# A change to a kernel

A Trainium2 kernel in raw Bass. Each change is traced through the code before it is run; then its result is given, and at the end why.

## The inputs

From the reference program:

~~~python
D_MODEL = 1024
BATCH = 1
SEQ = 256
DEPTH = 2
RMS_EPS = 1e-6
MIX_W = D_MODEL
A_HEADS = 4
A_HEAD_K = 128
A_HEAD_V = MIX_W // 2 // A_HEADS
A_KW = A_HEADS * A_HEAD_K
A_W = A_HEADS * A_HEAD_V
HGRN_CHUNK = 64
B_GROUPS = 4
B_W = MIX_W // 2
B_GROUP_DIM = B_W // B_GROUPS
GMLP_CHUNK = 128
EVEN_IN = 2 * A_KW + 2 * A_W + 2 * B_W
C_HEADS = 4
Q_LORA = 256
KV_LORA = 128
C_NOPE = 128
C_ROPE = 64
C_QK = C_NOPE + C_ROPE
C_V = MIX_W // 2 // C_HEADS
C_W = C_HEADS * C_V
ROPE_THETA = 10000.0
ATTN_Q_BLOCK = 128
D_HEADS = 4
D_HEAD_DIM = MIX_W // 2 // D_HEADS
D_W = D_HEADS * D_HEAD_DIM
MOBA_BLOCK = 256
MOBA_TOPK = 3
MOBA_Q_CHUNK = 64
ODD_IN = Q_LORA + KV_LORA + C_ROPE + 3 * D_W
PEER_HEADS = 8
PEER_N_KEYS = 128
PEER_N_EXPERTS = PEER_N_KEYS * PEER_N_KEYS
PEER_TOPK = 16
PEER_HALF = 128
PEER_QDIM = 2 * PEER_HALF
PEER_CHUNK = 128
GRID_W = 64
CTX_LEN = 256
N_MOD = 9
D_FF = 2816
A_HEADS_2 = 8
A_KV_HEADS = 2
A_HEAD_DIM = 64
WINDOW = 128
BLOCK = WINDOW
B_HEADS = 4
def setup_inputs(seed=0):
    out = dict(first_inputs(seed))
    for name, value in second_inputs(seed + 1).items():
        if name != "x":
            out[name + "_2"] = value
    return out
def setup_inputs(seed=0):
    import zlib
    import numpy as np
    out = dict(_drawn_inputs(seed))
    spreads = {}
    factors = {'l1_mla_cq_norm': 3.58,
     'l1_mla_q_norm': 3.876,
     'l1_mla_k_norm': 3.538,
     'l1_moba_q_norm': 4.386,
     'l1_moba_k_norm': 3.733,
     'b_mod_2': 5.022,
     'norm_g_2': 2.901,
     'w_a2_f_2': 3.355,
     'b_a_f_2': 8.0,
     'w_a2_b_2': 4.105,
     'b_a_b_2': 8.0,
     'sink_2': 64.0,
     'gla_g_2': 8.0,
     'pool_scale_2': 2.729}
    for name, (base, spread) in spreads.items():
        noise = np.random.default_rng([zlib.crc32(name.encode()), seed]).standard_normal(out[name].shape)
        drawn = base * np.exp(spread * noise) if base else spread * noise
        out[name] = jnp.asarray(drawn.astype(out[name].dtype))
    for name, factor in factors.items():
        out[name] = (out[name] * factor).astype(out[name].dtype)
    return out
~~~

## The kernel

This version passes the check below. Parts that the changes do not touch are left out, as marked.

~~~python
import math
from contextlib import ExitStack, contextmanager
import numpy as np
import concourse.bass as bass
from concourse import mybir
F32 = mybir.dt.float32
I32 = mybir.dt.int32
U32 = mybir.dt.uint32
F32R = mybir.dt.float32r
ALU = mybir.AluOpType
ACT = mybir.ActivationFunctionType
AX_X = mybir.AxisListType.X
P = 128
D = 1024
DC = D // P
T = 256
# ... lines 17 to 20 left out
PH, NK, PK = 8, 128, 16
HP = 2 * PH
TOKS = 4
RAWS = 4
AH, HC, NL = 4, 8, 5
CH, NOPE, ROPE = 4, 128, 64
QK = NOPE + ROPE
FF = 2816
FT = FF // P
NMOD = 9
MT = NMOD * D // P
BC = 64
NBC = T // BC
WH, WD, WG = 8, 64, 2
# ... lines 35 to 48 left out
ROW_AT, NROW = {}, 0
# ... lines 50 to 52 left out
UNIT = 1024
# ... lines 54 to 69 left out
class Stage:
# ... lines 71 to 74 left out
    def ps(self, name, shape):
        return self.ctx.enter_context(self.nc.psum_tensor(f"{self.name}_{name}", shape, F32))
    def sem(self, name):
        self.n_sems += 1
        return self.ctx.enter_context(
            self.nc.semaphore(f"{self.name}_{name}", STAGE_SEM + self.n_sems - 1))
# ... lines 81 to 83 left out
        st = Stage(nc, ctx, name)
# ... lines 85 to 88 left out
        self.eng, self.sem, self.n = eng, sem, 0
# ... lines 90 to 95 left out
def setup(nc, keep, dram, K):
# ... lines 97 to 102 left out
    K.x = sb("x_stream", [P, DC, T])
    K.xp = sb("x_normed", [P, 2, DC, T], F32R)
    K.cols = sb("cols", [P, NCOL])
    K.ones = sb("ones", [P, P])
    K.ident = sb("ident", [P, P])
    K.iota = sb("iota", [P, P])
    K.eps = sb("eps", [P, 1])
    K.lb = sb("lower_bound", [P, AH])
    K.nlb = sb("one_less_lower_bound", [P, AH])
    K.mod = [sb(f"mod{n}", [P, MT, 2 - n]) for n in range(2)]
    K.inv_freq = sb("inv_freq", [P, 32])
    K.cos, K.sin = sb("cos", [P, TT, 32]), sb("sin", [P, TT, 32])
    if (taken + MOVED) % LINE:
        sb("setup_end", [P, (LINE - (taken + MOVED) % LINE) // 4])
    K.col = lambda name: K.cols[:, COL_AT[name][0]:COL_AT[name][1]]
    K.row = lambda name: K.rows[:, ROW_AT[name][0]:ROW_AT[name][1]]
    with stage(nc, "setup") as st:
# ... lines 120 to 132 left out
        def _(sp):
            sp.dma_start(K.cols[:], dram["cols"]).then_inc(cols_in, 16)
            sp.dma_start(K.x[:], dram["x"]).then_inc(x_in, 16)
            at = ROW_AT["inv_freq"]
            sp.dma_start(K.inv_freq[:], dram["rows"][at[0]:at[1]].partition_broadcast(P)).then_inc(freq_in, 16)
# ... lines 138 to 176 left out
def keep_awake(pe, K, out, times):
    for _ in range(times):
        pe.matmul(out, K.ident[:], K.ident[:], start=True, stop=True, skip_group_check=True)
class Norm:
    late = False
    def __init__(self, st, K, tag, src, gain, shift=None, width=D, pair=None, raw=None, total=None,
                 all_vector=False):
        self.K, self.src, self.gain, self.shift, self.width = K, src, gain, shift, width
# ... lines 185 to 195 left out
        bank = st.ps(f"{tag}_total", [P, 512]) if total is None else total
# ... lines 197 to 229 left out
    def scalar_to(self, act, end):
        for c in range(self.scalar_at, end):
# ... lines 232 to 238 left out
            ins.then_inc(self.cut, 1)
# ... lines 240 to 247 left out
    def vector_to(self, dve, end):
        for c in range(self.vector_at, end):
            self.vector_scale(dve, min(c + 3, self.chunks))
            shift = 0.0 if self.shift is None else self.shift[:, c:c + 1]
            if self.pair is not None:
                if c % 2 and not self.all_vector:
                    continue
                dve.wait_ge(self.cut, c + 1)
# ... lines 256 to 262 left out
    def gpsimd(self, pool):
        for c in range(1, self.chunks, 2):
            pool.wait_ge(self.cut, c + 1)
            cut_lo(pool, self.pair[:, 1, c], self.sq[:, c], self.pair[:, 0, c]).then_inc(self.done_p, 1)
    def wait_high(self, eng, c):
        eng.wait_ge(self.cut, c + 1)
# ... lines 269 to 277 left out
        self.K, self.sq, self.sums, self.out, self.n = K, sq, sums, out, sq.shape[1] // P
# ... lines 279 to 301 left out
class Cut:
    late = False
    def __init__(self, st, tag, v, pair):
        self.v, self.pair, self.chunks = v, pair, v.shape[1]
        self.cut, self.done_v, self.done_p = (st.sem(f"{tag}_{x}") for x in ("cut", "done_v", "done_p"))
# ... lines 307 to 319 left out
    def scalar_to(self, act, end):
        for c in range(self.scalar_at, end):
            cut_hi(act, self.pair[:, 0, c], self.v[:, c]).then_inc(self.cut, 1)
        self.scalar_at = max(self.scalar_at, end)
    def vector_to(self, dve, end):
        for c in range(self.vector_at, end):
            if c % 2 == 0:
                dve.wait_ge(self.cut, c + 1)
                cut_lo(dve, self.pair[:, 1, c], self.v[:, c], self.pair[:, 0, c]).then_inc(self.done_v, 1)
        self.vector_at = max(self.vector_at, end)
    def gpsimd(self, pool):
        for c in range(1, self.chunks, 2):
            pool.wait_ge(self.cut, c + 1)
# ... lines 333 to 338 left out
        self.func, self.gate, self.src = func, gate, src
class Units:
    RAWS = 6
    def __init__(self, ring, blocks):
        self.ring, self.blocks, self.units, self.last_of = ring, blocks, [], []
# ... lines 344 to 366 left out
def project(nc, K, name, blocks, sources=lambda st: (), loads=(), ahead=None, beside=None):
    raws, pairs = Units.RAWS, 3
    with stage(nc, name) as st:
        loaded = [st.sem(f"loaded{s}") for s in range(raws)]
        cut, ready, product, evacuated, hi_out = (
            st.sem(x) for x in ("cut", "ready", "product", "evacuated", "hi_out"))
# ... lines 373 to 375 left out
        hi = st.sb("hi", [P, pairs, UNIT], F32R)
        lo = st.sb("lo", [P, pairs, UNIT], F32R)
        acc = st.ps("acc", [P, 2, 2 * 512])
# ... lines 379 to 444 left out
        def _(pool):
            pool.wait_ge(cut, 1)
            cut_lo(pool, view(lo[:, 0], 0)[0], view(raw[:, 0], 0)[0], view(hi[:, 0], 0)[0]).then_inc(ready_0, 1)
# ... lines 448 to 450 left out
        def _(act):
# ... lines 452 to 466 left out
            for n in range(len(units)):
# ... lines 468 to 471 left out
                cut_hi(act, view(hi[:, n % pairs], n)[0], view(raw[:, n % raws], n)[0]).then_inc(cut, 1)
# ... lines 473 to 485 left out
        def _(dve):
# ... lines 487 to 503 left out
            for n in range(len(units)):
                if n:
                    dve.wait_ge(cut, n + 1)
                    cut_lo(dve, view(lo[:, n % pairs], n)[0], view(raw[:, n % raws], n)[0],
                           view(hi[:, n % pairs], n)[0]).then_inc(ready, 1)
# ... lines 509 to 517 left out
def residual_units(K, ring, w, gate=None):
    return Units(ring, [Proj(w, n * 512, 512, K.xp[:], "+", K.x[:, 4 * n:4 * n + 4],
                   gate=None if gate is None else gate[:, 4 * n:4 * n + 4]) for n in range(2)])
# ... lines 521 to 529 left out
        K.rows = sb("hg_rows", [P, NROW])
# ... lines 531 to 543 left out
def hgrn(nc, K, q, f, v, og, mix, gmlp, next_units):
    LEVELS = NL - 1
    with stage(nc, "hgrn") as st:
# ... lines 547 to 549 left out
        across, out_sum, squared, gated_o = (st.sem(x) for x in ("across", "out_sum", "squared", "gated_o"))
# ... lines 551 to 564 left out
        gated = st.sb("gated", [P, AH, T])
        a_ps = st.ps("a", [P, AH, T])
        o_ps = st.ps("o", [P, AH, T])
# ... lines 568 to 697 left out
        def _(pe):
# ... lines 699 to 709 left out
            def level(n):
# ... lines 711 to 715 left out
                for h in range(AH):
                    for t in range(TT):
                        ts = slice(t * P, (t + 1) * P)
                        at = (h * TT + t) * P
# ... lines 720 to 745 left out
            mm.then_inc(out_sum, 1)
# ... lines 747 to 751 left out
        def _(act):
# ... lines 753 to 769 left out
            act.wait_ge(out_sum, 1)
            act.activation(sq[:], o_ps[:], ACT.Square).then_inc(squared, 1)
# ... lines 772 to 775 left out
        self.K, self.dram, self.u, self.gv, self.mix = K, dram, u, gv, mix
# ... lines 777 to 794 left out
        chain = Chain(dve, self.v_step)
# ... lines 796 to 816 left out
def peer(nc, K, dram, layer, beside):
    name = f"peer{layer}"
    with ExitStack() as keep:
        raw = tile_in_lines(nc, keep, f"{name}_raw", [P, RAWS, D])
        ring = tile_in_lines(nc, keep, f"{name}_ring", [P, RAWS, D])
# ... lines 822 to 833 left out
def peer_scores(nc, name, keys, q, ring, down, raw, beside):
    with stage(nc, f"{name}_s") as st:
# ... lines 836 to 838 left out
        acc = st.ps("acc", [P, 4, 4, NK])
# ... lines 840 to 849 left out
        def _(pe):
            for n in range(TT * 4):
# ... lines 852 to 854 left out
                for j in range(4):
                    hp, ts = 4 * b + j, slice(t * P, (t + 1) * P)
                    mm = pe.matmul(acc[:, n % 4, j], q[:, hp, ts], keys[:, hp], start=True, stop=True)
                mm.then_inc(product, 1)
        @block.scalar
        def _(act):
            for n in range(TT * 4):
                t, b = divmod(n, 4)
                act.wait_ge(product, n + 1)
                act.activation(s[:, t, 4 * b:4 * b + 4], acc[:, n % 4], ACT.Copy).then_inc(copied, 1)
# ... lines 865 to 868 left out
def peer_experts(nc, K, name, layer, dram, raw, ring):
    down, up, w_mod = dram[f"l{layer}_down"], dram[f"l{layer}_up"], dram["w_mod"][layer]
    BODIES = NK // RAWS
    NC = 2 - layer
    mod = K.mod[layer]
    BOTH = 5 * DC if NC == 2 else 0
    NS, EXP_AT, TURN_AT, TURNED_AT, ROUTE_AT, DIRECT = 48, 48, 52, 56, 60, 56
    TAIL = 88
    RING, G_RING = 4, 2
    BATCHES = T // TOKS
# ... lines 879 to 885 stand in the diff
        mod_in = [st.sem(f"mod_in{i}") for i in range(len(MOD_SLOTS))]
        cond_in, silued, mod_sum = (st.sem(x) for x in ("cond_in", "silued", "mod_sum"))
        hi_down, lo_pool, lo_vector, product, gelued, used, ones = (
            st.sem(x) for x in ("hi_down", "lo_pool", "lo_vector", "product", "gelued", "used", "ones"))
# ... lines 890 to 896 stand in the diff
        choice = st.sb("choice", [P, 3, T])
        dens = st.sb("dens", [P, 2, TT * PH])
        den, rden = dens[:, 0], dens[:, 1]
        tail = h[:, TAIL:].rearrange("p a t -> p (a t)")
        at = 0
        def part(size):
            nonlocal at
            at += size
            return tail[:, at - size:at]
        s = key_scores(ring)
# ... lines 907 to 909 left out
        idx = part(HP * PK).bitcast(U32).rearrange("p (a k) -> p a k", k=PK)
        idxf = part(HP * PK).rearrange("p (a k) -> p a k", k=PK)
        pos, half = (part(PH * PK).bitcast(U32).rearrange("p (h k) -> p h k", k=PK) for _ in range(2))
        halff = part(PH * PK).rearrange("p (h k) -> p h k", k=PK)
        pick = choice[:, 0:2].rearrange("p n (t e) -> p n t e", t=TT)
# ... lines 915 to 924 stand in the diff
        block = st.ctx.enter_context(nc.Block())
        def conditions(tile):
            return 2 if tile < BOTH else 1
        def products_before(tile):
            return tile + min(tile, BOTH)
        parts = [(tile, c) for tile in range(MT) for c in range(conditions(tile))]
        def up_parts(n):
            return [x for i, x in enumerate(parts) if MOD_FROM + i * (NK - MOD_FROM - 2) // len(parts) == n]
# ... lines 933 to 937 left out
        def top16(dve, chain, src, rows, values, indices):
            for first in (0, 8):
                for r in range(rows):
                    ins = dve.max(values[:, r, first:first + 8], src[:, r])
                chain(ins)
                for r in range(rows):
                    ins = dve.max_index(indices[:, r, first:first + 8], values[:, r, first:first + 8], src[:, r])
                chain(ins)
                if first == 0:
# ... lines 947 to 950 left out
        def _(sp):
            def load_mod(tile):
                slot = tile % len(MOD_SLOTS)
                if tile >= len(MOD_SLOTS):
                    sp.wait_ge(mod_sum, products_before(tile - len(MOD_SLOTS) + 1))
                sp.dma_start(ring[:, MOD_SLOTS[slot]], w_mod[tile]).then_inc(mod_in[slot], 16)
            def load_up(n):
                if n >= RAWS:
                    sp.wait_ge(lo_up, n - RAWS + 1)
                sp.dma_start(raw[:, n % RAWS], up[:, n]).then_inc(up_in[n % RAWS], 16)
            for n in range(NK - RAWS):
                wait_lo_down(sp, n)
                sp.dma_start(raw[:, n % RAWS], down[n + RAWS]).then_inc(down_in[n % RAWS], 16)
            for n in range(RAWS):
                wait_lo_down(sp, NK - RAWS + n)
                load_up(n)
                if n == 0:
                    sp.wait_ge(routed, BATCHES)
                    sp.dma_start(ring[:, 2:2 + NC], dram["cond"][0:NC].partition_broadcast(P)).then_inc(cond_in, 16)
            for tile in range(2):
# ... lines 971 to 977 stand in the diff
                    if c == conditions(tile) - 1 and tile + len(MOD_SLOTS) < MT:
                        load_mod(tile + len(MOD_SLOTS))
        @block.tensor
        def _(pe):
            def score(n, k, lo_sem, before, freed=None, freed_before=0):
# ... lines 983 to 986 left out
                for c in range(DC):
                    w = hi[:, k % 2, c * P:(c + 1) * P]
                    pe.matmul(out, w, K.xp[:, 0, c], start=c == 0, stop=False)
                    pe.matmul(out, w, K.xp[:, 1, c], start=False, stop=False)
                pe.wait_ge(lo_sem, n + (1 - before))
                for c in range(DC):
                    mm = pe.matmul(out, lo[:, k % 2, c * P:(c + 1) * P], K.xp[:, 0, c], start=False, stop=c == DC - 1)
# ... lines 994 to 996 left out
            with pe.Fori(1, NS // RAWS) as i:
# ... lines 998 to 1011 left out
            def route(b, k, first=False):
                pe.wait_ge(hot_w, b + 1)
                if not first:
# ... lines 1015 to 1019 left out
            for k in range(RING):
                score(ROUTE_AT + k, k, lo_vector, NS, used, DIRECT)
                route(k, k, k < G_RING)
            with pe.Fori(1, BATCHES // RING) as i:
                for k in range(RING):
                    score(i * RING + (k + ROUTE_AT), k, lo_vector, NS, used, DIRECT)
# ... lines 1026 to 1055 stand in the diff
                if not preloaded:
                    act.wait_ge(down_in[k], i * 16)
                if not first:
                    act.wait_ge(product, i * RAWS + k - 1)
                cut_hi(act, hi[:, k % 2], raw[:, k]).then_inc(hi_down, 1)
            def gelu(n, k):
                act.activation(h[:, bass.ds(n, 1), :], s_banks[k].unsqueeze(1), ACT.Gelu_apprx_tanh)\
# ... lines 1063 to 1065 left out
            def weigh_hot(b, k):
                act.wait_ge(hot, b + 1)
                for a in range(TOKS):
                    ins = act.activation(hots[k][:, 0, a], hots[k][:, 0, a], ACT.Copy,
                                         scale=choice[:, 2, bass.ds(b * TOKS + a, 1)])
# ... lines 1071 to 1075 left out
            with act.Fori(1, EXP_AT // RAWS) as i:
# ... lines 1077 to 1092 left out
            with act.Fori(0, BATCHES // RING - 1) as i:
# ... lines 1094 to 1097 left out
            for n in range(ROUTE_END - RING, NK):
# ... lines 1099 to 1102 left out
            def cut_up_raw(i, k):
                act.wait_ge(up_in[k], i * 16 + 16)
                cut_hi(act, hi[:, k % 2], raw[:, k]).then_inc(hi_up, 1)
            def cut_h(n, k):
                cut_hi(act, h_hi[:, k % 2:k % 2 + 1], h[:, bass.ds(n, 1), :]).then_inc(hi_h, 1)
            act.wait_ge(product, NK - 1)
            gelu_in_place((NK - 2) % RAWS)
            cut_up_raw(0, 0)
            act.wait_ge(product, NK)
            gelu_in_place((NK - 1) % RAWS)
            act.wait_ge(weighted, BATCHES)
            cut_h(0, 0)
            cut_up_raw(0, 1)
            cut_h(1, 1)
            for k in range(2, RAWS):
# ... lines 1118 to 1127 stand in the diff
                    cut_up_raw(i, k)
        @block.gpsimd
        def _(pool):
            def low_down(i, k):
                pool.wait_ge(hi_down, i * RAWS + k + 1)
                cut_lo(pool, lo[:, k % 2], raw[:, k], hi[:, k % 2]).then_inc(lo_pool, 1)
            with pool.Fori(0, NS // RAWS) as i:
# ... lines 1135 to 1137 left out
            for a in range(DIRECT, NK, 18):
                ins = pool.memset(h[:, a:a + 18], 1.0)
            ins.then_inc(ones, 1)
            with pool.Fori(0, BODIES) as i:
                for k in range(RAWS):
                    n = i * RAWS + k
                    pool.wait_ge(hi_h, n + 1)
                    cut_lo(pool, h_lo[:, k % 2:k % 2 + 1], h[:, bass.ds(n, 1), :], h_hi[:, k % 2:k % 2 + 1])\
                        .then_inc(lo_h, 1)
        @block.vector
        def _(dve):
# ... lines 1149 to 1179 left out
            def low_down(n):
                dve.wait_ge(hi_down, n + 1)
                cut_lo(dve, lo[:, n % 2], raw[:, n % RAWS], hi[:, n % 2]).then_inc(lo_vector, 1)
# ... lines 1183 to 1188 left out
            def make_hots(b):
                both = [P, 2, TOKS, P]
                if b >= RING:
                    dve.wait_ge(routed, b - RING + 1)
                dve.tensor_tensor(hots[b % RING], K.iota[:].unsqueeze(1).unsqueeze(1).to_broadcast(both),
                                  choice[:, 0:2, b * TOKS:(b + 1) * TOKS].unsqueeze(3).to_broadcast(both),
# ... lines 1195 to 1201 left out
            for n in range(NS, NK):
# ... lines 1203 to 1212 left out
            def low_up(n):
                dve.wait_ge(hi_up, n + 1)
                cut_lo(dve, lo[:, n % 2], raw[:, n % RAWS], hi[:, n % 2]).then_inc(lo_up, 1)
            def product_of(tile, n):
                slot = tile % len(MOD_SLOTS)
                done = products_before(tile) + n
                if n == 0:
# ... lines 1220 to 1226 stand in the diff
            use(NK - 1)
            for n in range(1, NK):
                low_up(n)
                for tile, c in up_parts(n):
# ... lines 1231 to 1239 stand in the diff
def attend(nc, K, name, heads, chunks_of, mask, beside):
    units = [(h, t) for h in heads for t in range(TT)]
    J = len(heads)
    S_RING = 3
    with stage(nc, name) as st:
        scored, masked, shifted, exped, inverted = (
            st.sem(x) for x in ("scored", "masked", "shifted", "exped", "inverted"))
        turned, copied, product, spread, laid, stored, v_step = (
            st.sem(x) for x in ("turned", "copied", "product", "spread", "laid", "stored", "v_step"))
# ... lines 1249 to 1254 left out
        s_ps = st.ps("s", [P, S_RING, 512])
        t_ps = st.ps("t", [P, 2, 512])
        o_ps = st.ps("o", [P, 2, 512])
        r_ps = st.ps("r", [P, 512])
# ... lines 1259 to 1273 left out
        def _(pe):
# ... lines 1275 to 1289 left out
            def combine(n):
# ... lines 1291 to 1293 left out
                if t == 0 and j >= 2:
                    pe.wait_ge(stored, j - 1)
# ... lines 1296 to 1325 left out
        def _(dve):
# ... lines 1327 to 1359 left out
            def store(j):
                h = heads[j]
                dve.wait_ge(product, 2 * j + 2)
                dve.wait_ge(laid, j + 1)
                dve.tensor_tensor(h.out, o_ps[rows(h), j % 2, 0:T], spread_rows[rows(h), j % 2], ALU.mult)\
                    .then_inc(stored, 1)
# ... lines 1366 to 1376 left out
        def _(act):
# ... lines 1378 to 1395 left out
            def lay(j):
                at = rows(heads[j])
                act.wait_ge(spread, j + 1)
                if j >= 2:
                    act.wait_ge(stored, j - 1)
                act.activation(spread_rows[at, j % 2], r_ps[at, 0:T], ACT.Copy).then_inc(laid, 1)
# ... lines 1402 to 1428 left out
def token_norm_rope(nc, K, name, items, turns, beside=None, copies_on_vector=False):
# ... lines 1430 to 1537 left out
        self.K, self.dram = K, dram
# ... lines 1539 to 1552 left out
        chain = Chain(dve, self.v_step)
# ... lines 1554 to 1579 left out
        self.K, self.key, self.turned_key, self.key_squares = K, key, turned_key, key_squares
# ... lines 1581 to 1646 left out
        K = self.K
        self.chain = chain = Chain(dve, self.step)
# ... lines 1649 to 1664 left out
def turn_heads(nc, K, qc, kv, turned_key, key_squares, angles, qd, kd, qt, kt, qpt, kpt, causal):
    half, RING = ROPE // 2, 8
    with stage(nc, "mla_qk") as st:
# ... lines 1668 to 1722 left out
        def _(dve):
# ... lines 1724 to 1753 left out
            for n in by_vector:
                needs, src, dst, gain = turns[n]
                dve.wait_ge(turned, n + 1)
                out, at = dst, t_ps[0:dst.shape[0], n % RING, 0:T]
                if gain is None:
                    dve.tensor_copy(out, at).then_inc(copied_v, 1)
                else:
                    dve.tensor_scalar(out, at, gain, None, ALU.mult).then_inc(copied_v, 1)
def mla_moba(nc, K, dram):
    with ExitStack() as keep:
# ... lines 1764 to 1776 left out
        K.rows = sb("rows", [P, NROW])
# ... lines 1778 to 1780 left out
        def sources(st):
            both = st.ps("latent_totals", [P, 2, 512])
# ... lines 1783 to 1809 left out
class Modulation:
    def __init__(self, K, layer):
        self.K, self.layer, self.m = K, layer, K.mod[layer]
# ... lines 1813 to 1818 left out
    def gate(self, k, s=0):
# ... lines 1820 to 1827 left out
    def vector(self, dve):
        K, layer, m = self.K, self.layer, self.m
        bias = K.col("b_mod_2")[:, layer * MT:(layer + 1) * MT]
        for s, count in ((0, MT), (1, 5 * DC))[:m.shape[2]]:
# ... lines 1832 to 1839 left out
        for k in (0, 2):
            for s in range(m.shape[2] if k == 0 else 1):
                dve.tensor_scalar(self.gate(k, s), self.gate(k, s), 0.5, None, ALU.mult)
        if layer == 1:
            dve.tensor_tensor(self.gate(1), self.gate(1), K.col("pool_scale_2"), ALU.mult)
class Stream:
    def __init__(self, x, gain, shift, gate, pair, load=None):
        self.x, self.gain, self.shift, self.gate, self.pair, self.load = x, gain, shift, gate, pair, load
def swiglu(nc, K, name, wi, wo, streams):
    n_s = len(streams)
    raws = 4
    with stage(nc, name) as st:
        w1_in = [st.sem(f"w1_in{s}") for s in range(raws)]
        w2_in = [st.sem(f"w2_in{s}") for s in range(raws)]
        stream_in = st.sem("stream_in")
        hi_1, lo_1, product, silued, gated, g_hi, g_lo = (
            st.sem(x) for x in ("hi_1", "lo_1", "product", "silued", "gated", "g_hi", "g_lo"))
        lo_0 = st.sem("lo_0")
        hi_2, lo_2, out_sum, stored = (st.sem(x) for x in ("hi_2", "lo_2", "out_sum", "stored"))
        raw = st.sb("raw", [P, raws, D])
        hi, lo = st.sb("hi", [P, 2, D], F32R), st.sb("lo", [P, 2, D], F32R)
        g = moving_tile(nc, st.ctx, f"{name}_g", [P, 2, FT, n_s * T])
        gv = st.sb("gv", [P, 2, n_s * T])
        sl = st.sb("silu", [P, 2, n_s * T])
# ... lines 1864 to 1871 stand in the diff
        block = st.ctx.enter_context(nc.Block())
        @block.sync
        def _(sp):
            for n in range(raws):
                if n == 2:
                    for x in streams:
# ... lines 1878 to 1888 left out
            with sp.Fori(2, FT // 2) as i:
# ... lines 1890 to 1892 left out
            def second(f, slot):
                sp.dma_start(raw[:, slot], wo[f]).then_inc(w2_in[slot], 16)
            for f in range(raws):
                sp.wait_ge(lo_1, 2 * FT - raws + f - 1)
                second(f, f)
            for f in range(4, 6):
                sp.wait_ge(lo_2, f - (raws - 1))
                second(f, f % raws)
            with sp.Fori(1, (FT - 2) // 4) as i:
                for k in range(4):
                    sp.wait_ge(lo_2, i * 4 + k + 2 - (raws - 1))
                    second(i * 4 + k + 2, (k + 2) % raws)
        @block.tensor
        def _(pe):
            def begin(s):
# ... lines 1908 to 1926 left out
                for j in range(2):
                    for c in range(DC):
                        n.wait_chunk(pe, c)
                        mm = mul(j, hi, 1, c, last=c == DC - 1)
                    if s == n_s - 1:
# ... lines 1932 to 1934 left out
            keep_awake(pe, K, acc[:, 0, 0:P], 5)
            begin(0)
            if n_s == 2:
                norms[1].tensor_spread(pe)
                begin(1)
            def first(i, k, j):
# ... lines 1941 to 1943 left out
                for c in range(DC):
                    w = hi[:, j, c * P:(c + 1) * P]
                    for s, x in enumerate(streams):
                        at = out[:, s * T:(s + 1) * T]
                        pe.matmul(at, w, x.pair[:, 0, c], start=c == 0 and s == 0, stop=False, skip_group_check=True)
                        pe.matmul(at, w, x.pair[:, 1, c], start=False, stop=False, skip_group_check=True)
                pe.wait_ge(lo_1, unit - 1)
                for c in range(DC):
                    w = lo[:, j, c * P:(c + 1) * P]
                    for s, x in enumerate(streams):
                        mm = pe.matmul(out[:, s * T:(s + 1) * T], w, x.pair[:, 0, c], start=False,
                                       stop=c == DC - 1, skip_group_check=True)
                mm.then_inc(product, 1)
            for j in range(2):
                first(0, 1, j)
            with pe.Fori(1, FT // 2) as i:
                for k in range(2):
                    pe.wait_ge(gated, i * 2 + k - 1)
                    for j in range(2):
                        first(i, k, j)
# ... lines 1964 to 1981 stand in the diff
                pe.wait_ge(gated, FT)
            for k in range(2):
                second(k, k, k == 0)
            with pe.Fori(0, (FT - 2) // 4) as i:
                for k in range(4):
                    second(i * 4 + k + 2, k % 2)
            if n_s == 2:
                pe.wait_ge(stored, 1)
            keep_awake(pe, K, acc[:, 0, 0:P], 12)
        @block.scalar
        def _(act):
            def squares(s):
                if streams[s].load is not None:
                    act.wait_ge(stream_in, 16)
                norms[s].scalar_squares(act)
            def cut_first(i, k, j, fresh=False):
# ... lines 1998 to 2000 left out
                cut_hi(act, hi[:, j], raw[:, 2 * k + j]).then_inc(hi_1, 1)
            def silu(f, k, fresh=False):
                act.wait_ge(product, f * 2 + 1)
                if not fresh:
                    act.wait_ge(gated, f - 1)
                act.activation(sl[:, k], au(k, 0), ACT.Silu).then_inc(silued, 1)
            def cut_g(f, k):
                act.wait_ge(gated, f + 1)
                cut_hi(act, g[:, 0, bass.ds(f, 1)], gv[:, k:k + 1]).then_inc(g_hi, 1)
# ... lines 2010 to 2014 left out
            if n_s == 2:
# ... lines 2016 to 2033 left out
            def cut_second(f, slot, last_load):
                act.wait_ge(w2_in[slot], last_load)
                cut_hi(act, hi[:, slot % 2], raw[:, slot]).then_inc(hi_2, 1)
            for f in range(2):
                act.wait_ge(product, 2 * FT - 1 + f)
                cut_second(f, f, 16)
            with act.Fori(0, (FT - 2) // 4) as i:
                for k in range(4):
                    act.wait_ge(out_sum, i * 4 + k + 1)
                    cut_second(i * 4 + k + 2, (k + 2) % raws, i * 16 + (16 if k < 2 else 32))
        @block.gpsimd
        def _(pool):
            for j in range(2):
                pool.wait_ge(hi_1, j + 1)
                cut_lo(pool, lo[:, j], raw[:, j], hi[:, j]).then_inc(lo_0, 1)
        @block.vector
        def _(dve):
            def low_first(i, k, j):
                dve.wait_ge(hi_1, i * 4 + 2 * k + j + 1)
                cut_lo(dve, lo[:, j], raw[:, 2 * k + j], hi[:, j]).then_inc(lo_1, 1)
            def gate(f, k, fresh=False):
                dve.wait_ge(silued, f + 1)
# ... lines 2056 to 2058 left out
                dve.tensor_tensor(gv[:, k], au(k, 1), sl[:, k], ALU.mult).then_inc(gated, 1)
            def low_g(f, k):
                dve.wait_ge(g_hi, f + 1)
                cut_lo(dve, g[:, 1, bass.ds(f, 1)], gv[:, k:k + 1], g[:, 0, bass.ds(f, 1)]).then_inc(g_lo, 1)
# ... lines 2063 to 2065 left out
            if n_s == 2:
# ... lines 2067 to 2069 left out
            if n_s == 2:
# ... lines 2071 to 2074 left out
            gate(0, 0, True)
            def first_body(i, fresh=False):
                for k in range(2):
                    for j in range(2):
                        low_first(i, k, j)
                    gate(i * 2 + k - 1, 1 - k, fresh and k == 0)
                    low_g(i * 2 + k - 2, k)
            first_body(1, True)
            with dve.Fori(2, FT // 2) as i:
                first_body(i)
            gate(FT - 1, 1)
            for f in (FT - 2, FT - 1):
                low_g(f, f % 2)
            def low_second(f, slot):
                dve.wait_ge(hi_2, f + 1)
                cut_lo(dve, lo[:, slot % 2], raw[:, slot], hi[:, slot % 2]).then_inc(lo_2, 1)
            for f in range(2):
                low_second(f, f)
            with dve.Fori(0, (FT - 2) // 4) as i:
# ... lines 2094 to 2101 stand in the diff
def window_gla(nc, K, dram, M, ctx, beside):
    with ExitStack() as keep:
        def sb(name, shape, dt=F32):
            return tile_in_lines(nc, keep, f"wg_{name}", shape, dt)
        mix = sb("mix", [P, DC, T])
        K.rows = sb("rows", [P, NROW])
        w, x = dram["w_in"], K.xp[:]
        gq, gk, gv = sb("gq", [P, 2, T]), sb("gk", [P, 2, 2, T]), sb("gv", [P, 2, TT, 512])
        gr, zg = sb("gr", [P, 4, T]), sb("zg", [16, 2, 2, T])
# ... lines 2111 to 2114 left out
        with ExitStack() as early:
# ... lines 2116 to 2124 left out
            blocks += [Proj(w, 1792, 512, x, "f", gr[:], ACT.Silu)]
            project(nc, K, "wg_in", blocks, lambda st: [
                Norm(st, K, "n", K.x, M.gain(1), M.shift(1), pair=K.xp),
                Norm(st, K, "nc", ctx, M.gain(1, 1), M.shift(1, 1), pair=ctx_pair),
            ], [(table[:], dram["rope_table"]), (K.rows[:], dram["rows"].partition_broadcast(P)), (w_a2[:], dram["w_a2"])])
        out = residual_units(K, sb("ring", [P, Units.RAWS, UNIT]), dram["w_out"], M.gate(1))
        with ExitStack() as late:
# ... lines 2132 to 2143 left out
            for i in range(WH):
                at, g = WD * (i % 2), i // (WH // WG)
# ... lines 2146 to 2154 left out
        self.K, self.q, self.k, self.modulation = K, gq, gk, modulation
# ... lines 2156 to 2231 left out
        self.K, self.w, self.zg, self.flow, self.mask = K, w, zg, flow, mask
# ... lines 2233 to 2238 left out
        self.acc = st.ps("decays_acc", [P, 4, 2 * T])
# ... lines 2240 to 2277 left out
def gla(nc, K, flow, v, gr, mix, next_units):
    with stage(nc, "gla") as st:
        v_step, turned, copied, summed = (st.sem(x) for x in ("v_step", "turned", "copied", "summed"))
        preloaded = [st.sem(f"preloaded{n}") for n in range(Units.RAWS)]
        scored, selected, stated, out_sum = (st.sem(x) for x in ("scored", "selected", "stated", "out_sum"))
# ... lines 2283 to 2287 left out
        sq, gated = (flow.z[:, 2 * i:2 * i + 2].rearrange("p a (f t) -> p a f t", f=2) for i in range(2))
        t_ps = st.ps("t", [P, 2, 512])
        d_ps = st.ps("d", [P, 4, 512])
        o_ps = st.ps("o", [P, 2, 2, T])
# ... lines 2292 to 2334 left out
        def _(act):
# ... lines 2336 to 2340 left out
            act.wait_ge(out_sum, 2)
            act.activation(sq, o_ps[:], ACT.Square).then_inc(squared, 1)
            head_norms.scalar(act)
        @block.tensor
        def _(pe):
# ... lines 2346 to 2354 left out
            def add(d):
# ... lines 2356 to 2358 left out
                for par in range(2):
                    for s in range(2):
                        for n in range(par, NBC, 2):
                            rows = slice(BC * par, BC * par + BC)
                            for h in range(4):
                                f, at = h // 2, BC * (h % 2)
# ... lines 2365 to 2376 left out
            def own(d):
                pe.wait_ge(selected, d + 1)
                for par in range(2):
                    for f in range(2):
                        for t in range(TT):
                            h = 2 * f + par
                            pe.matmul(o_ps[:, par, f, t * P:(t + 1) * P], v[:, 0, t, h * P:(h + 1) * P],
                                      att2[:, d, par, f, t], start=d == 0 and f == 0 and t == 0, stop=False,
                                      skip_group_check=True)
            def carried(d):
                pe.wait_ge(stated, d + 1)
                for par in range(2):
                    rows = slice(BC * par, BC * par + BC)
                    for f in range(2):
                        for n in range(NBC):
                            mm = pe.matmul(o_ps[:, par, f, n * BC:(n + 1) * BC], states2[rows, d, n, f],
                                           qg2[rows, d, f, n * BC:(n + 1) * BC], start=False, stop=d == 1,
                                           skip_group_check=True)
                mm.then_inc(out_sum, 1)
# ... lines 2396 to 2407 left out
def pool_mix(nc, K, dram, M):
    pad = 16
    wide = T + 2 * pad
    with stage(nc, "pool") as st:
# ... lines 2412 to 2417 left out
        acc = st.ps("acc", [P, DC, T])
# ... lines 2419 to 2431 left out
        def _(dve):
# ... lines 2433 to 2440 left out
            for g, (back, ahead) in enumerate(((1, 0), (1, 1), (2, 2), (4, 4))):
                lo, hi = 8, wide - 8
# ... lines 2443 to 2469 left out
def second_block(nc, K, dram, mods, out):
    for layer, M in enumerate(mods):
        first = Stream(K.x, M.gain(0), M.shift(0), M.gate(0), K.xp)
# ... lines 2473 to 2487 left out
def finish(nc, K, out):
    with stage(nc, "finish") as st:
        stored = st.sem("stored")
# ... lines 2491 to 2494 left out
        def _(sp):
            for c in range(0, DC, 4):
                sp.wait_ge(norm.done_v, c + 4)
                sp.dma_start(out[:, c:c + 4], y[:, c:c + 4]).then_inc(stored, 16)
            sp.wait_ge(stored, 16 * 2)
# ... lines 2500 to 2513 left out
        K = Store()
# ... lines 2515 to 2523 left out
def layouts(a):
# ... lines 2525 to 2530 left out
    at = [(np.floor(t / 64)[:, None] * freqs).astype(np.float32), ((t % 64)[:, None] * freqs).astype(np.float32)]
# ... lines 2532 to 2574 left out
~~~

## The check

Each version is built for the chip and then run in the instruction-level simulator with its race detector on. The run must end, and the outputs must be finite and agree with the reference within bounds. A version can fail by a data race, a semaphore race, a deadlock, NaN or inf, wrong values, a read of memory that it has not written, or a refusal by the build. The simulator fills memory that was never written with NaN and refuses most reads of bytes that still belong to an earlier tile. The race detector takes semaphore waits and drains, with what follows from them, as order. Queue order serves between TensorE's matmuls and transposes, except in the row-tile case below; on another engine it does not order a compute instruction's write after an earlier compute instruction's read, whatever the distance. It also counts as data races, when nothing orders them, two engines on one PSUM bank and 32-partition quadrant, reads included; two matmuls from different row tiles of one tiling mode into one bank and quadrant; and two Pool instructions in which different Q7 cores both read or both write the same 16 partitions, the cores being counted from each operand's start partition. A wait on an engine's compute instruction covers its earlier compute instructions. Most reads of SBUF or PSUM bytes last written under another tensor's name are refused, padding included.

## Change 1, to the kernel above

~~~diff
--- before.py
+++ after.py
@@ -879,7 +879,7 @@
     ROUTE_END = ROUTE_AT + BATCHES
     MOD_SLOTS = (0, 1, 3)
     WASTE = 2
-    MOD_FROM = 2 * RAWS
+    MOD_FROM = 3 * RAWS
     with stage(nc, f"{name}_e") as st:
         down_in = [st.sem(f"down_in{i}") for i in range(RAWS)]
         up_in = [st.sem(f"up_in{i}") for i in range(RAWS)]
@@ -890,7 +890,8 @@
         v_step, shifted, exped, chosen, turned, copied = (
             st.sem(x) for x in ("v_step", "shifted", "exped", "chosen", "turned", "copied"))
         hot, hot_w, routed, weighted = (st.sem(x) for x in ("hot", "hot_w", "routed", "weighted"))
-        hi_up, lo_up, hi_h, lo_h, out_sum = (st.sem(x) for x in ("hi_up", "lo_up", "hi_h", "lo_h", "out_sum"))
+        hi_up, lo_up, hi_h, lo_h, out_sum, added = (
+            st.sem(x) for x in ("hi_up", "lo_up", "hi_h", "lo_h", "out_sum", "added"))
         hi = st.sb("hi", [P, 2, D], F32R)
         lo = st.sb("lo", [P, 2, D], F32R)
         h = st.sb("h", [P, NK, T])
@@ -915,10 +916,10 @@
         top = choice[:, 2].rearrange("p (t h j) -> p t h j", t=TT, h=PH)
         hots = [ring[:, i].rearrange("p (n a e) -> p n a e", n=2, a=TOKS) for i in range(RING)]
         h_hi, h_lo = K.xp[:, 0, 0:2], K.xp[:, 1, 0:2]
-        s_ps = st.ps("s", [P, D])
-        c_ps = st.ps("c", [P, D])
-        o_ps = st.ps("o", [P, DC, T])
-        conds = [s_ps, c_ps]
+        out = st.ps("out", [P, DC, 2, T])
+        s_ps = out[:, 0:2].rearrange("p c a t -> p (c a t)")
+        o_ps = out[:, 4:8].rearrange("p c a t -> p (c a) t")
+        conds = [h[:, 4 * n:4 * n + 4].rearrange("p a t -> p (a t)") for n in range(NC)]
         g_ps = o_ps[:, 4:].rearrange("p (k c) t -> p k (c t)", k=G_RING)
         t_ps = o_ps[:, 4:7, :]
         s_banks = [s_ps[:, 0:T], s_ps[:, 512:512 + T], o_ps[:, 0], o_ps[:, 2]]
@@ -971,7 +972,7 @@
                 load_mod(tile)
             for n in range(NK - RAWS):
                 load_up(n + RAWS)
-                if n == RAWS - 1:
+                if n == MOD_FROM - RAWS:
                     sp.wait_ge(silued, NC)
                     load_mod(2)
                 for tile, c in up_parts(n):
@@ -1026,30 +1027,41 @@
                     route(i * RING + k, k)
             for n in range(ROUTE_END, NK):
                 score(n, n % RAWS, lo_vector, NS, used, DIRECT)
-            def accumulate(i, k, first=False):
-                n = i * RAWS + k
+            def high(c, k, first=False):
+                pe.matmul(out[:, c], hi[:, k % 2, c * P:(c + 1) * P], K.xp[:, :, k % 2], start=first, stop=False,
+                          skip_group_check=True)
+            def low(c, k):
+                return pe.matmul(out[:, c, 0], lo[:, k % 2, c * P:(c + 1) * P], h_hi[:, k % 2], start=False,
+                                 stop=False, skip_group_check=True)
+            def accumulate(n, k, first=False):
                 pe.wait_ge(hi_up, n + 1)
                 pe.wait_ge(lo_h, n + 1)
                 for c in range(DC):
-                    w = hi[:, k % 2, c * P:(c + 1) * P]
-                    pe.matmul(o_ps[:, c], w, h_hi[:, k % 2], start=first and c % 2 == 0, stop=False,
-                              skip_group_check=True)
-                    pe.matmul(o_ps[:, c], w, h_lo[:, k % 2], start=False, stop=False, skip_group_check=True)
+                    high(c, k, first)
                 pe.wait_ge(lo_up, n + 1)
                 for c in range(DC):
-                    mm = pe.matmul(o_ps[:, c], lo[:, k % 2, c * P:(c + 1) * P], h_hi[:, k % 2], start=False,
-                                   stop=False, skip_group_check=True)
+                    mm = low(c, k)
                 mm.then_inc(out_sum, 1)
-            keep_awake(pe, K, c_ps[:, 0:P], 5)
+            def accumulate_by_chunks(n):
+                pe.wait_ge(hi_up, n + 1)
+                pe.wait_ge(lo_h, n + 1)
+                pe.wait_ge(lo_up, n + 1)
+                for c in range(DC):
+                    high(c, n)
+                    low(c, n).then_inc(out_sum, 1)
+            keep_awake(pe, K, out[:, 2, 0, 0:P], 5)
             pe.wait_ge(weighted, BATCHES)
             pe.wait_ge(used, NK - DIRECT)
             for k in range(RAWS):
-                accumulate(0, k, k == 0)
-            with pe.Fori(1, BODIES) as i:
+                accumulate(k, k, k == 0)
+            with pe.Fori(1, BODIES - 1) as i:
                 for k in range(RAWS):
-                    accumulate(i, k)
-            pe.wait_ge(mod_sum, products_before(MT))
-            keep_awake(pe, K, s_ps[:, 0:P], 10)
+                    accumulate(i * RAWS + k, k)
+            for n in range(NK - RAWS, NK - 1):
+                accumulate(n, n % RAWS)
+            accumulate_by_chunks(NK - 1)
+            pe.wait_ge(added, 1)
+            keep_awake(pe, K, out[:, 0, 0, 0:P], 10)
         @block.scalar
         def _(act):
             def cut_down(i, k, first=False, preloaded=False):
@@ -1118,10 +1130,16 @@
                 act.wait_ge(out_sum, k - 1)
                 cut_h(k, k)
                 cut_up_raw(0, k)
-            act.wait_ge(cond_in, 16)
-            for n in range(NC):
-                act.activation(conds[n][:], ring[:, 2 + n], ACT.Silu).then_inc(silued, 1)
-            with act.Fori(1, BODIES) as i:
+            for n in range(RAWS, MOD_FROM):
+                act.wait_ge(out_sum, n - 1)
+                cut_h(n, n % RAWS)
+                cut_up_raw(n // RAWS, n % RAWS)
+                if n == 2 * RAWS:
+                    act.wait_ge(cond_in, 16)
+                    act.wait_ge(lo_h, 2 * RAWS)
+                    for c in range(NC):
+                        act.activation(conds[c], ring[:, 2 + c], ACT.Silu).then_inc(silued, 1)
+            with act.Fori(MOD_FROM // RAWS, BODIES) as i:
                 for k in range(RAWS):
                     act.wait_ge(out_sum, i * RAWS + k - 1)
                     cut_h(i * RAWS + k, k)
@@ -1220,7 +1238,7 @@
                     dve.wait_ge(mod_in[slot], 16 * (tile // len(MOD_SLOTS) + 1))
                 if done:
                     dve.wait_ge(mod_sum, done)
-                dve.tensor_tensor_reduce(ring[:, WASTE], ring[:, MOD_SLOTS[slot]], conds[n][:], 1.0, 0.0, ALU.mult,
+                dve.tensor_tensor_reduce(ring[:, WASTE], ring[:, MOD_SLOTS[slot]], conds[n], 1.0, 0.0, ALU.mult,
                                          ALU.add, mod[:, tile, n:n + 1]).then_inc(mod_sum, 1)
             use(NK - 2)
             low_up(0)
@@ -1231,9 +1249,10 @@
                     if tile == c == 0:
                         dve.wait_ge(silued, NC)
                     product_of(tile, c)
-            dve.wait_ge(out_sum, NK)
-            for c in range(0, DC, 2):
-                dve.tensor_tensor(K.x[:, c:c + 2], o_ps[:, c:c + 2], K.x[:, c:c + 2], ALU.add)
+            for c in range(DC):
+                dve.wait_ge(out_sum, NK + c)
+                chain(dve.tensor_tensor(K.x[:, c], out[:, c, 1], K.x[:, c], ALU.add))
+                dve.tensor_tensor(K.x[:, c], out[:, c, 0], K.x[:, c], ALU.add).then_inc(added, 1)
 class Head:
     def __init__(self, qk, v, out, scale, sink=None):
         self.qk, self.v, self.out, self.scale, self.sink = qk, v, out, scale, sink
@@ -1864,8 +1883,9 @@
         acc = st.ps("acc", [P, 8, 512])
         au = lambda k, j: acc[:, 2 * k + j, 0:n_s * T]
         def out_ps(s, c):
-            at = 4 * (s if n_s == 2 else 1) + c // 2
-            return acc[:, at, (c % 2) * T:(c % 2 + 1) * T]
+            if n_s == 2:
+                return acc[:, c, s * T:(s + 1) * T]
+            return acc[:, 4 + c // 2, (c % 2) * T:(c % 2 + 1) * T]
         norms = [Norm(st, K, f"n{n}", x.x, x.gain, x.shift, pair=x.pair, total=acc[:, 7 - n],
                       all_vector=True)
                  for n, x in enumerate(streams)]
@@ -1964,18 +1984,17 @@
             def second(f, k, start=False):
                 pe.wait_ge(g_lo, f + 1)
                 pe.wait_ge(hi_2, f + 1)
-                gs = lambda cut, s: g[:, cut, bass.ds(f, 1), s * T:(s + 1) * T]
+                gs = lambda cut: g[:, cut, bass.ds(f, 1)].rearrange("p o t -> p (o t)")
+                outs = [acc[:, c] if n_s == 2 else out_ps(0, c) for c in range(DC)]
                 for c in range(DC):
                     w = hi[:, k, c * P:(c + 1) * P]
-                    for s in range(n_s):
-                        pe.matmul(out_ps(s, c), w, gs(0, s), start=start and c % 2 == 0, stop=False,
-                                  skip_group_check=True)
-                        pe.matmul(out_ps(s, c), w, gs(1, s), start=False, stop=False, skip_group_check=True)
+                    pe.matmul(outs[c], w, gs(0), start=start and (n_s == 2 or c % 2 == 0), stop=False,
+                              skip_group_check=True)
+                    pe.matmul(outs[c], w, gs(1), start=False, stop=False, skip_group_check=True)
                 pe.wait_ge(lo_2, f + 1)
                 for c in range(DC):
-                    for s in range(n_s):
-                        mm = pe.matmul(out_ps(s, c), lo[:, k, c * P:(c + 1) * P], gs(0, s), start=False,
-                                       stop=False, skip_group_check=True)
+                    mm = pe.matmul(outs[c], lo[:, k, c * P:(c + 1) * P], gs(0), start=False, stop=False,
+                                   skip_group_check=True)
                 mm.then_inc(out_sum, 1)
             keep_awake(pe, K, acc[:, 7, 0:P], 6)
             if n_s == 2:
@@ -2094,8 +2113,8 @@
                 for k in range(4):
                     low_second(i * 4 + k + 2, (k + 2) % raws)
             dve.wait_ge(out_sum, FT)
-            for s, x in enumerate(streams):
-                for c in range(DC):
+            for c in range(DC):
+                for s, x in enumerate(streams):
                     ins = dve.scalar_tensor_tensor(out=x.x[:, c], in0=out_ps(s, c), scalar=x.gate[:, c:c + 1],
                                                    in1=x.x[:, c], op0=ALU.mult, op1=ALU.add)
                 ins.then_inc(stored, 1)
~~~

### Trace

1. The hunks, in order.
 - MOD_FROM goes from 8 to 12 (RAWS = 4).
 - There is a new semaphore `added`.
 - PSUM tensors s, c and o become one `out` [P, 8, 2, 256]. s_ps and o_ps become views of it, and `conds` moves into SBUF rows `h[:, 4n:4n+4]`.
 - SP issues `load_mod(2)` at n = 8 instead of 3.
 - The PE's `accumulate` becomes 512 wide, with one bank per chunk. The last expert is summed by chunks, and the mod_sum wait gives way to `added`.
 - ACT unrolls n = 4..11 and computes the Silu at n = 8.
 - `conds[n][:]` becomes `conds[n]`. The final DVE add makes two passes per chunk.
 - In swiglu, `out_ps` for two streams becomes bank c; the matmuls of `second` span both streams; the loops of the final add are swapped, so `stored` counts chunks.

2. PSUM layout. `out` is 8·2·256·4 = 16 KiB per partition, all 8 banks, and `out[:, c]` is exactly bank c. The old s (2 banks), c (2) and o (4) also came to 8. s_ps covers banks 0-1 and o_ps covers 4-7, so `s_banks` lie in banks 0, 1, 4, 5, and `g_ps` and `t_ps` lie in 6-7. Both rearranges merge contiguous dims. Banks 2-3 stay idle until `keep_awake(pe, K, out[:, 2, 0, 0:P], 5)`.

3. Does the first `accumulate` hit banks 0-1 or 4-7 while another engine still reads them? Before it the PE executes `pe.wait_ge(weighted, BATCHES)` and `pe.wait_ge(used, NK - DIRECT)`, 72 uses. ACT runs both last `gelu_in_place` calls before `cut_h(0, 0)`, and `accumulate` waits `lo_h` 1, which follows hi_h 1 and so both gelus. DVE ends with `use(NK - 1)`, which is covered by `used`. The body of `use` is left out, but its count is what the PE already waited for on banks 4-5. These waits close the question.

4. Accumulation arithmetic. `high` multiplies by `K.xp[:, :, k % 2]`, [P, 2, 256], where index 0 is h_hi and index 1 is h_lo. The result goes to `out[:, c]`, 512 columns in one bank, which is the limit the Trainium skill gives in its PSUM page. `low` adds lo·h_hi to `out[:, c, 0]`. For n = 0, `start=first` is set once for each c, so each clear touches its own bank. That page states that the clear covers the whole 2 KiB bank, and no other chunk shares it. The later `low` finds its bits set and adds. The total is out0 + out1, the same three products as before.

5. Trips and counts. Static n = 0..3; Fori i = 1..30 gives n = 4..123; then 124, 125, 126; then 127 by chunks with k = 127, so slot 1. out_sum reaches 127 after n = 126, then 128..135. DVE waits `NK + c` = 128..135, so chunk c is complete when it is read. ACT's largest wait is 126, at n = 127. Only the PE increments out_sum. While DVE reads bank c, the PE writes bank c+1 or later.

6. Reuse of hi, lo and xp slots. `cut_h(n)` and `cut_up_raw` follow out_sum n-1, meaning expert n-2 is finished. At n = 4 the wait is 3; at n = 11 it is 10; the Fori then starts at i = 3, n = 12, with 11. up_in for n = 8 needs slot 0 at 48, which load_up(8) supplies. Pool's h_lo write waits hi_h, and DVE's lo write waits hi_up, both after that out_sum wait. Closed.

7. `conds` overwrites h rows 0-7 (0-3 if NC = 1). Is anything still reading them? ACT reads row n in `cut_h` and Pool reads it in its `cut_lo`. Before writing, ACT executes `act.wait_ge(lo_h, 2 * RAWS)`, so Pool has finished rows 0..7. Pool waited hi_h 8, which makes ACT's own eight reads complete too; ACT queue order alone would not order write after read. DVE's weighting of those rows precedes `weighted`, awaited earlier. Pool's work on row 8 lies outside. No later instruction shown reads rows 0-7 as h, and every row was written under the name h.

8. Readers of `conds`: DVE waits `silued` NC when `tile == c == 0`, and `up_parts` now starts at n = 12. The `tensor_tensor_reduce` takes [P, 1024] from ring and from h, both SBUF at partition 0, so the quadrant hazard of the Trainium skill's VectorE page does not arise. The cond rows sit in ring 2 and 3. WASTE = 2 is first overwritten by DVE after silued, and slot 3 is loaded by SP after `sp.wait_ge(silued, NC)`.

9. Can SP deadlock at n = 8? It issues load_up(12) after lo_up 9, which needs hi_up 9. ACT does `cut_up_raw(2, 0)` for n = 8 before the Silu, with up_in filled at SP trip 4. ACT's further waits are cond_in, issued before this loop, and lo_h 8, already reachable. DVE has no products before 12. After that, tile 2 with NC = 2 starts at part i = 4, n = 16, and its load was issued at SP trip 8. The last part, i = 111, falls at 12 + 12654 // 112 = 124. It loads nothing further, so SP's end at 123 misses none; with 72 parts the last is also 12 + 8094 // 72 = 124. No cycle.

10. The removed `mod_sum` wait protected s_ps while it held a cond. PSUM no longer does. The last `keep_awake` writes bank 0 after `added` 1, which sits on DVE's second read of bank 0. DVE's two adds into K.x[:, c] are separated by `chain`, a step that `top16` also uses; its class body and its creation in this block are left out. Each add has one PSUM input.

11. swiglu with two streams: `acc[:, c]` takes g for both, [P, 512]. `start` is set for every c at f = 0, one bank each. Stage-one readers of banks 0-3 are closed by `pe.wait_ge(gated, FT)`, since gate FT-1 follows its silu. For one stream the banks stay 4 + c // 2, with the start at even c; odd c finds cleared bits and overwrites. The rearrange merges a size-1 dim.

12. Does the changed count of `stored` let the PE in early? `ins.then_inc` now follows the inner stream loop, once per chunk. `stored` 1 therefore means both streams of chunk 0, all of bank 0, are read, and `keep_awake(pe, K, acc[:, 0, 0:P], 12)` writes only bank 0. DVE then reads banks 1-7. No other reader of `stored` is printed in swiglu.

13. Weighing: SBUF tiles and the PSUM total do not grow, and one semaphore is added. The riskiest new access is ACT's Silu into h rows 0-7, which `act.wait_ge(lo_h, 2 * RAWS)` closes for Pool and for ACT itself. Next is `keep_awake` in bank 0, closed by `added` and `stored`. What remains open is left-out code, such as the creation of `chain` or a local name `out`. The forecast is that the version passes.

Verdict before the run: it passes the check (chance of passing: 85 in 100).

### Result

The version passed the check. It also gave the right result on a Trainium2 chip.

## Why change 1 passed

A near version failed with a data race:

~~~text
PsumBankConflict: PSUM bank conflict (core 0): DVE READ(peer0_e_out) and the earlier PE WRITE(peer0_e_out) both use PSUM bank 0, partitions 0-31, and nothing orders them: the earlier instruction is PE instruction #6684 and engine DVE is only synchronized with PE instructions through #6667.
Prior Instruction I-4322 :  PE Matmult wait:S[peer0_e_lo_up]>=127 out=[dt.float32@peer0_e_out_set:[[4096, 128], [1, 256]]] in=[dt.float32r@x_normed_set:[[4096, 128], [1, 256]], dt.float32r@peer0_e_lo_set:[[2048, 128], [1, 128]]] start_tensor_calc=False stop_tensor_calc=False tile_size=(128, 128) tile_position=(0, 0) 
[cut]
~~~

From that version to this one (the hunks that bear on the fault; 4 others are left out):

~~~diff
--- before.py
+++ after.py
@@ -881,5 +881,4 @@
     WASTE = 2
     MOD_FROM = 3 * RAWS
-    NARROW = 2
     with stage(nc, f"{name}_e") as st:
         down_in = [st.sem(f"down_in{i}") for i in range(RAWS)]
@@ -1029,19 +1028,26 @@
             for n in range(ROUTE_END, NK):
                 score(n, n % RAWS, lo_vector, NS, used, DIRECT)
-            def accumulate(n, k, first=False, narrow=False):
+            def high(c, k, first=False):
+                pe.matmul(out[:, c], hi[:, k % 2, c * P:(c + 1) * P], K.xp[:, :, k % 2], start=first, stop=False,
+                          skip_group_check=True)
+            def low(c, k):
+                return pe.matmul(out[:, c, 0], lo[:, k % 2, c * P:(c + 1) * P], h_hi[:, k % 2], start=False,
+                                 stop=False, skip_group_check=True)
+            def accumulate(n, k, first=False):
                 pe.wait_ge(hi_up, n + 1)
                 pe.wait_ge(lo_h, n + 1)
                 for c in range(DC):
-                    w = hi[:, k % 2, c * P:(c + 1) * P]
-                    if narrow:
-                        pe.matmul(out[:, c, 0], w, h_hi[:, k % 2], start=False, stop=False, skip_group_check=True)
-                        pe.matmul(out[:, c, 0], w, h_lo[:, k % 2], start=False, stop=False, skip_group_check=True)
-                    else:
-                        pe.matmul(out[:, c], w, K.xp[:, :, k % 2], start=first, stop=False, skip_group_check=True)
+                    high(c, k, first)
                 pe.wait_ge(lo_up, n + 1)
                 for c in range(DC):
-                    mm = pe.matmul(out[:, c, 0], lo[:, k % 2, c * P:(c + 1) * P], h_hi[:, k % 2], start=False,
-                                   stop=False, skip_group_check=True)
+                    mm = low(c, k)
                 mm.then_inc(out_sum, 1)
+            def accumulate_by_chunks(n):
+                pe.wait_ge(hi_up, n + 1)
+                pe.wait_ge(lo_h, n + 1)
+                pe.wait_ge(lo_up, n + 1)
+                for c in range(DC):
+                    high(c, n)
+                    low(c, n).then_inc(out_sum, 1)
             keep_awake(pe, K, out[:, 2, 0, 0:P], 5)
             pe.wait_ge(weighted, BATCHES)
@@ -1052,6 +1058,7 @@
                 for k in range(RAWS):
                     accumulate(i * RAWS + k, k)
-            for n in range(NK - RAWS, NK):
-                accumulate(n, n % RAWS, narrow=n >= NK - NARROW)
+            for n in range(NK - RAWS, NK - 1):
+                accumulate(n, n % RAWS)
+            accumulate_by_chunks(NK - 1)
             pe.wait_ge(added, 1)
             keep_awake(pe, K, out[:, 0, 0, 0:P], 10)
@@ -1243,11 +1250,8 @@
                         dve.wait_ge(silued, NC)
                     product_of(tile, c)
-            dve.wait_ge(out_sum, NK - NARROW)
-            for c in range(0, DC, 2):
-                ins = dve.tensor_tensor(K.x[:, c:c + 2], out[:, c:c + 2, 1], K.x[:, c:c + 2], ALU.add)
-            chain(ins)
-            dve.wait_ge(out_sum, NK)
-            for c in range(0, DC, 2):
-                dve.tensor_tensor(K.x[:, c:c + 2], out[:, c:c + 2, 0], K.x[:, c:c + 2], ALU.add).then_inc(added, 1)
+            for c in range(DC):
+                dve.wait_ge(out_sum, NK + c)
+                chain(dve.tensor_tensor(K.x[:, c], out[:, c, 1], K.x[:, c], ALU.add))
+                dve.tensor_tensor(K.x[:, c], out[:, c, 0], K.x[:, c], ALU.add).then_inc(added, 1)
 class Head:
     def __init__(self, qk, v, out, scale, sink=None):
~~~

The place most open to failure is the last add. Each chunk fills a whole bank through `out[:, c]`, and DVE now starts adding before the PE has finished every chunk. The rule comes from the message and the Trainium skill's PSUM page: two engines may not touch one bank and quadrant unordered, even at disjoint columns.

In the near version `dve.wait_ge(out_sum, NK - NARROW)` let DVE go at 126, after experts 0 to 125. It then read the high half `out[:, c:c + 2, 1]`, while the last two experts still wrote the low half `out[:, c, 0]` of the same banks. The message shows this: the PE write waits `peer0_e_lo_up` >= 127, so it belongs to expert 126. It covers 256 columns of bank 0. It is #6684, 17 past the #6667 that DVE was synchronized with, which fits 16 narrow matmuls and then the first `low`.

Here `low(c, n).then_inc(out_sum, 1)` ends bank c, and `dve.wait_ge(out_sum, NK + c)` waits 128 to 135, one per bank. The count is 127 before the last expert, so chunk c brings exactly 128 + c. The later write to bank 0 waits `added` 1, which sits on DVE's second read of that bank.

The trace in hindsight. The forecast was right. Step 5 decided it: 127 after expert 126, then 128 to 135, one bank each. One sentence there is too wide: "the PE writes bank c+1 or later" holds for the expert sums only, since the last `keep_awake` writes bank 0 while DVE may be reading banks 1 to 7. Step 10 supplies the line that closes that, `pe.wait_ge(added, 1)`.

Step 13 ranked the Silu into h rows 0-7 first, ahead of the shared banks where the near version failed. Step 3 rested on the left-out body of `use`, and step 10 on the left-out `chain`; the pass settles both for the simulator.

To carry over. When a final PSUM read is moved ahead of the last matmuls, check for each bank and quadrant that the semaphore value awaited comes after the last matmul into that bank that does not itself wait for the read, whichever columns are read.
